# A change to a kernel

A Trainium2 kernel in Tile. Each change is traced through the code before it is run; then its result is given, and at the end why.

## The inputs

From the reference program:

~~~python
D_MODEL = 1024
BATCH = 1
SEQ = 1024
DEPTH = 2
N_MIXERS = 2
CONV_WIDTH = 31
POOL_WINDOWS = (2, 4, 8, 16)
N_POOL_GROUPS = len(POOL_WINDOWS)
POOL_GROUP_DIM = D_MODEL // N_POOL_GROUPS
D_FF = ((8 * D_MODEL // 3 + 255) // 256) * 256
N_ADA = 6
EPS = 1e-6
N_CONV_LAYERS = (DEPTH + 1) // 2
N_POOL_LAYERS = DEPTH // 2
kernel_name = "hybrid_conformer_conv_multiscale_pool_trunk"
_drawn_inputs = setup_inputs
def setup_inputs(seed: int = 0) -> dict:
    key = jax.random.key(seed)
    ks = iter(jax.random.split(key, 32))
    D, F = D_MODEL, D_FF
    nrm = lambda shape, s: jax.random.normal(next(ks), shape, jnp.float32) * s
    return {
        "x": nrm((BATCH, SEQ, D), 1.0),
        "c": nrm((BATCH, D), 1.0),
        "ada_w": nrm((DEPTH, D, N_ADA * D), 0.5 * D ** -0.5),
        "ada_b": nrm((DEPTH, N_ADA * D), 0.01),
        "norm_mix_g": 1.0 + nrm((DEPTH, D), 0.02),
        "norm_ffn_g": 1.0 + nrm((DEPTH, D), 0.02),
        "conv_w1": nrm((N_CONV_LAYERS, D, 2 * D), D ** -0.5),
        "conv_b1": nrm((N_CONV_LAYERS, 2 * D), 0.01),
        "conv_wdw": nrm((N_CONV_LAYERS, CONV_WIDTH, D), CONV_WIDTH ** -0.5),
        "conv_bdw": nrm((N_CONV_LAYERS, D), 0.01),
        "conv_ln_g": 1.0 + nrm((N_CONV_LAYERS, D), 0.02),
        "conv_ln_b": nrm((N_CONV_LAYERS, D), 0.01),
        "conv_w2": nrm((N_CONV_LAYERS, D, D), D ** -0.5),
        "conv_b2": nrm((N_CONV_LAYERS, D), 0.01),
        "pool_w": nrm((N_POOL_LAYERS, N_POOL_GROUPS, POOL_GROUP_DIM, POOL_GROUP_DIM), POOL_GROUP_DIM ** -0.5),
        "pool_ls": 1.0 + nrm((N_POOL_LAYERS, D), 0.02),
        "ffn_w_gate": nrm((DEPTH, D, F), D ** -0.5),
        "ffn_w_up": nrm((DEPTH, D, F), D ** -0.5),
        "ffn_w_down": nrm((DEPTH, F, D), F ** -0.5),
        "final_g": 1.0 + nrm((D,), 0.02),
    }
def setup_inputs(seed=0):
    import zlib
    import numpy as np
    out = dict(_drawn_inputs(seed))
    spreads = {}
    factors = {'ada_b': 2.817,
     'norm_mix_g': 3.078,
     'norm_ffn_g': 2.879,
     'conv_b1': 8.0,
     'conv_bdw': 5.308,
     'conv_ln_g': 3.871,
     'conv_ln_b': 8.0,
     'conv_b2': 5.964,
     'pool_ls': 4.758,
     'final_g': 2.836}
    for name, (base, spread) in spreads.items():
        noise = np.random.default_rng([zlib.crc32(name.encode()), seed]).standard_normal(out[name].shape)
        drawn = base * np.exp(spread * noise) if base else spread * noise
        out[name] = __import__('jax').numpy.asarray(drawn.astype(out[name].dtype))
    for name, factor in factors.items():
        out[name] = (out[name] * factor).astype(out[name].dtype)
    return out
~~~

## The kernel

This version passes the check below. Parts that the changes do not touch are left out, as marked.

~~~python
import math
from contextlib import ExitStack, contextmanager
import concourse.bass as bass
import concourse.tile as tile
from concourse import mybir
from concourse.masks import make_identity
from concourse._compat import with_exitstack
F32 = mybir.dt.float32
F32R = mybir.dt.float32r
I32 = mybir.dt.int32
AF = mybir.ActivationFunctionType
ALU = mybir.AluOpType
MUL, ADD, SUB = ALU.mult, ALU.add, ALU.subtract
P = 128
D = 1024
S = 1024
# ... lines 17 to 23 left out
PHALO = max(WINDOWS) - 1
# ... lines 25 to 39 left out
FIRST = 4
# ... lines 41 to 70 left out
PRICES = {
    "V": {"": (0.07, 0.00104, 0.06)},
    "G": {"": (0.15, 0.0026, 0.06), "tensor_scalar": (0.2, 0.0009, 0.06), "memset": (0.06, 0.0, 0.0), "tensor_copy": (0.2, 0.0, 0.0)},
# ... lines 74 to 79 left out
class Engine:
    def __init__(self, eng, key, clock, prices, order):
        self.eng, self.key, self.clock, self.prices, self.order = eng, key, clock, prices, order
        self.spent = 0.0
    def price(self, name, n, scalars=0):
        fixed, each, scalar = self.prices.get(name, self.prices[""])
# ... lines 86 to 97 left out
def trunk(ctx, tc, xT, c, vec, ada, adan, w1f, w1, wdg, w2, wgu, wdn, wpl, out):
    nc = tc.nc
    ctx.enter_context(tc.manual_schedule(engines={mybir.EngineType.PE}))
    clock = {"PE": 0.0, "V": 0.0, "G": 0.0, "S": 0.0}
    V_ = Engine(nc.vector, "V", clock, PRICES["V"], lambda i: order(i))
    G_ = Engine(nc.gpsimd, "G", clock, PRICES["G"], lambda i: order(i))
    S_ = Engine(nc.scalar, "S", clock, PRICES["S"], lambda i: order(i))
    engines = {"V": V_, "G": G_, "S": S_}
    last_mm = [None]
    behind = [False]
    edge = mybir.DependencyInfo(mybir.DependencyClass.NoSync, mybir.DependencyReason.DATA)
# ... lines 109 to 112 left out
    def order(ins):
        if behind[0] and last_mm[0] is not None:
            tc.add_manual_dep(ins.ins, last_mm[0], edge, reason="behind the products")
        return ins
    class Dma:
        def dma_start(self, *a):
            return order(nc.sync.dma_start(*a))
    sync = Dma()
    class SoftDma:
        def dma_start(self, *a):
            clock["G"] = max(clock["G"], clock["PE"]) + 0.9
            return order(nc.gpsimd.dma_start(*a))
    soft = SoftDma()
    last_load = [None]
    def load_next(dst, src):
        d = nc.sync.dma_start(dst, src)
        if last_load[0] is not None:
            tc.add_manual_dep(d.ins, last_load[0], edge, reason="loads in order")
# ... lines 131 to 139 left out
    slots = ctx.enter_context(tc.tile_pool(name="slots", bufs=KT))
    wts = ctx.enter_context(tc.tile_pool(name="wts", bufs=W_BUFS))
    raws = ctx.enter_context(tc.tile_pool(name="raws", bufs=RAW_BUFS))
    tmp = ctx.enter_context(tc.tile_pool(name="tmp", bufs=2))
    ps = ctx.enter_context(tc.tile_pool(name="ps", bufs=BANKS, space=bass.MemoryType.PSUM))
# ... lines 145 to 155 left out
        behind[0] = not t.urgent
        before = {k: engines[k].spent for k in "VG"}
        with tc.high_priority(offset=0 if t.urgent else -LATER):
            moved = t.step(e)
        behind[0] = False
# ... lines 161 to 214 left out
    TMPW = max(n for _, n in CHUNKS)
    def block(tag, name, dt=F32R):
        pool, bufs = (raws, RAW_BUFS if tag == "raw" else ADA_BUFS) if tag in ("raw", "ada") else (slots, KT if tag[0] == "h" else KT // 2)
        return pool.tile([P, 2, 512], dt, tag=tag, name=nm(name), bufs=bufs)
# ... lines 219 to 222 left out
        return slots.tile([P, 2, WSLOT], dt, tag=f"u{ch.i}", name=nm(name), bufs=KT // 2)
# ... lines 224 to 228 left out
        return ps.tile([P, 512], F32, tag="mm", name=nm(name))
    def spare_bank(name):
        return ps.tile([P, 512], F32, tag="ca", name=nm(name), bufs=2)
# ... lines 232 to 238 left out
    def temp(n, name="t", bufs=0):
        t = tmp.tile([P, TMPW], F32, tag=name if bufs else "t", name=nm(name), bufs=bufs or 4)
        return t[:, :n]
    def window(n, name):
        t = tmp.tile([P, PHALO + TMPW], F32, tag="win", name=nm(name), bufs=3)
        return t[:, :n]
# ... lines 245 to 261 left out
    crow = raws.tile([P, D], F32, tag="raw", name="crow")[0:1]
# ... lines 263 to 265 left out
    S_.activation(tmp.tile([P, 16], F32, tag="col0", name="first_act", bufs=1)[:, 0:1], ones[:, 0:1], AF.Silu)
# ... lines 267 to 282 left out
    scale_m, scale_f, gate_m, gate_f = (gains[:, i] for i in range(4))
# ... lines 284 to 286 left out
    st = {}
    def ada_dot(w, l, j, k):
        b = (l * 6 + j) * KT + k
        V_.scalar_tensor_tensor(w, w, 1.0, cact, op0=MUL, op1=MUL, accum_out=mod[:, b : b + 1])
    def ada_load(src, queue=sync):
# ... lines 292 to 316 left out
    def ada_gains(l, j, k, n, eng):
        b = (l * 6 + j) * KT + k
        m = mod[:, b : b + n]
        lk = l * KT + k
        if j in (1, 4):
# ... lines 322 to 324 left out
            eng.tensor_tensor(dst, dst, V(g, lk, n), op=MUL)
        elif j in (2, 5):
            dst = (gate_m if j == 2 else gate_f)[:, lk : lk + n]
            eng.tensor_scalar(dst, m, 1.0, None, op0=ADD)
            if j == 2 and l == 0:
                eng.tensor_tensor(gate_b, dst, V("conv_b2", k, n), op=MUL)
            if j == 2 and l % 2 == 1:
                eng.tensor_tensor(dst, dst, V("pool_ls", k, n), op=MUL)
    Q = D // 4
    def ada_columns(js):
        todo = [(j, k) for j in js for k in range(KT)]
        src = lambda j, k: adan[k, :, (j - 2) * D : (j - 1) * D]
        ws = [ada_load(src(*t)) for t in todo[:ADA_BUFS]]
        for i, (j, k) in enumerate(todo):
            yield "load"
# ... lines 340 to 344 left out
            clock["PE"] -= 1.3
            if i + ADA_BUFS < len(todo):
                ws.append(ada_load(src(*todo[i + ADA_BUFS])))
            if k == KT - 1 and (j != 3 or not held[0]):
                yield from columns_done(j, acc)
            elif k == KT - 1:
                held_back.append((j, acc))
    held, held_back = [False], []
    def columns_done(j, acc):
        rows = temp(Q)
        S_.copy(rows, acc[:, :Q])
# ... lines 356 to 364 left out
    def shift(l, j, k):
        b = (l * 6 + j) * KT + k
        return mod[:, b : b + 1]
    def load_weight(src, n=D, load=nc.sync.dma_start, summed=False):
        raw = raws.tile([P, D], F32, tag="raw", name=nm("raw"))[:, :n]
        dst = raw if len(src.shape) == 2 else raw.rearrange("p (a b) -> p a b", a=src.shape[1])
        load(dst, src)
        wt = wts.tile([P, 2, D], F32R, tag="w", name=nm("w"))
        S_.copy(wt[:, 0, :n], raw)
        if summed:
            S_.activation(wt[:, 1, :n], raw, AF.Copy, scale=-1.0)
            low = wt[:, 1, :n]
            order(nc.gpsimd.dma_start(low if len(src.shape) == 2 else low.rearrange("p (a b) -> p a b", a=src.shape[1]), src, accum_op=ADD))
            clock["G"] = max(clock["G"], clock["PE"]) + 1.0
            return wt
        (V_ if st.get("own") else either(n)).tensor_tensor(wt[:, 1, :n], raw, wt[:, 0, :n].bitcast(F32), op=SUB)
        if st.get("own"):
            lows[id(wt)] = V_.last.ins, wt
        return wt
    def products(out, wt, k, act, first, last, o=0, n=None, more=False):
        wk = slice(k * P, (k + 1) * P)
        for i, (wp, a) in enumerate(((0, 0), (0, 1), (1, 0))):
            cols = act[a][:, o : o + n] if n else act[a]
            matmul(out, wt[:, wp, wk], cols, start=first and i == 0, stop=last and i == 2, more=more)
    def rsqrt(v, y, t):
        V_.tensor_scalar(y.bitcast(I32), v.bitcast(I32), 1, None, op0=ALU.logical_shift_right)
        V_.tensor_scalar(y.bitcast(I32), y.bitcast(I32), -1, 0x5F3759DF, op0=MUL, op1=ADD)
        yield
        for _ in range(3):
            V_.tensor_tensor(t, v, y, op=MUL)
            yield
            V_.scalar_tensor_tensor(t, t, -0.5, y, op0=MUL, op1=MUL)
            yield
            V_.scalar_tensor_tensor(y, t, 1.5, y, op0=ADD, op1=MUL)
            yield
    def mean_rsqrt(acc, n, keep=False, when="stats", loose=False, early=False):
# ... lines 401 to 406 left out
        V_.tensor_scalar(v, v, EPS, None, op0=ADD)
# ... lines 408 to 411 left out
        done = V_.last.ins.name
        for ins in [] if loose else recent + (beside if early else []) + [lows[id(wt)][0] for wt in st.get("loaded", [])[1:] if id(wt) in lows]:
            tc.add_manual_dep(ins, done, edge, reason="behind the root")
        recent.clear()
        yield "spread" if loose else "root"
        r = spare_bank("rstd") if "taps_done" in st else bank("rstd")
# ... lines 418 to 422 left out
        held = temp(n, "ny", 2)
        S_.copy(held, r)
        return held
    def biased(ch):
        for k in range(KT):
            S_.activation(x[ch.i][k], x[ch.i][k], AF.Identity, bias=gate_b[:, k : k + 1])
    class Squares:
        def __init__(self, ch, psum=False):
            self.ch, self.acc, self.psum, self.waiting = ch, None, psum, []
        def square(self, k):
            ch = self.ch
            if k == 0:
                self.acc = sq = bank("acc") if self.psum else temp(ch.n, "acc", 2)
            else:
                sq = temp(ch.n)
                self.waiting.append(sq)
            S_.activation(sq, x[ch.i][k], AF.Square)
        def sum(self, last):
            was = self.acc
            if self.psum and last:
                self.acc = temp(self.ch.n, "acc", 2)
# ... lines 444 to 448 left out
    def sum_sq(srcs, n):
        acc = None
        for s in srcs:
            if acc is None:
                acc = temp(n, "acc", 2)
                S_.activation(acc, s, AF.Square)
            else:
                sq = temp(n)
                S_.activation(sq, s, AF.Square)
# ... lines 458 to 463 left out
        acc = yield from sum_sq(x[ch.i], ch.n)
# ... lines 465 to 471 left out
    def modulated(ch, l, ffn, h, rstd, k):
        lk = l * KT + k
        t = temp(ch.n)
        sc = (scale_f if ffn else scale_m)[:, lk : lk + 1]
        sh = shift(l, 3 if ffn else 0, k)
        V_.scalar_tensor_tensor(t, x[ch.i][k], sc, rstd, op0=MUL, op1=MUL)
        hi, lo = h[k]
        S_.activation(hi, t, AF.Identity, bias=sh)
        V_.scalar_tensor_tensor(lo, t, sh, hi.bitcast(F32), op0=ADD, op1=SUB)
    def norm(ch, l, ffn, key, keep=False, squares=None):
        blocks = [block(f"h{ch.i}", "h") for _ in range(KT)]
        h = st[key] = [(b[:, 0], b[:, 1]) for b in blocks]
        st["blocks", ch.i] = blocks
        if squares is not None:
            rstd = yield from mean_rsqrt(squares.acc, ch.n, keep, loose=ch.i and not l)
        else:
            rstd = yield from rms(ch, keep)
        quiet[0] = ffn and not l
        for k in range(KT):
            if k == HOLD_TAPS:
                quiet[0] = False
            modulated(ch, l, ffn, h, rstd, k)
            yield
    units = []
    def unit(emit, *weights):
        units.append((weights, emit))
    def direct(src):
        return lambda: load_weight(src)
    def run_units(cap, early):
# ... lines 501 to 504 left out
        def ahead(free):
            while queue and len(loaded) + used[0] - free < cap:
                src = queue.pop(0)
                loaded.append(src() if callable(src) else load_weight(src, summed=True))
# ... lines 509 to 532 left out
    def conv_glu(ch, p, ba, bg):
        u = st["u", ch.i, p]
        sg = temp(ch.n)
        S_.activation(sg, bg, AF.Sigmoid, bias=V("conv_b1", KT + p))
        if ch.i == 0 and PE_TAPS.get(p) == CW:
            V_.scalar_tensor_tensor(ba, ba, V("conv_b1", p), sg, op0=ADD, op1=MUL)
            pair = wpair(B, "us", F32R)
            hi, lo = st["us", p] = [pair[:, i, : ch.width] for i in range(2)]
            for part in (hi, lo):
                G_.memset(part[:, HALO - 2 : HALO].bitcast(F32), 0.0)
            S_.copy(hi[:, HALO:], ba)
            V_.tensor_tensor(lo[:, HALO:], ba, hi[:, HALO:].bitcast(F32), op=SUB)
            S_.copy(uhalo[:, p, :], ba[:, ch.n - HALO :])
            return
        V_.scalar_tensor_tensor(u[:, HALO:], ba, V("conv_b1", p), sg, op0=ADD, op1=MUL)
        if ch.i == 0:
            V_.scalar_tensor_tensor(uhalo[:, p, :], ba[:, ch.n - HALO :], V("conv_b1", p), sg[:, ch.n - HALO :], op0=ADD, op1=MUL)
    def conv_in(*todo, fine=4):
        def emit(take):
            got = {}
            for each in todo:
                if each is None:
                    finish(T["norm_b"])
                    continue
                ch, p = each
                conv_u(ch, p)
                wts = got.setdefault(p, [])
                b = [bank("a"), bank("g")]
                for i in range(2):
                    if len(wts) == i:
                        wts.append(take())
# ... lines 564 to 568 left out
                if ch.i == 0 and PE_TAPS.get(p, 0) < CW:
                    T["taps", 0, p] = Taps(A, p)
# ... lines 571 to 574 left out
        tiles = list(dict.fromkeys(e[1] for e in todo if e))
        unit(emit, *[w1[p, i] for p in tiles for i in range(2)])
    def split_u(p):
        u = st["u", 0, p][:, HALO - 2 : HALO - 2 + A.n]
        hi, lo = st["us", p] = pair("h0", "us")
        S_.copy(hi, u)
        either(A.n).tensor_tensor(lo, u, hi.bitcast(F32), op=SUB)
    def pe_taps(p):
        groups = tap_groups(p)
        us = []
        for i, js in enumerate(groups):
            def emit(take, i=i, js=js):
                if i == 0:
                    st["tap", p] = bank("tap")
                b, wt = st["tap", p], take()
                for q, j in enumerate(js):
# ... lines 591 to 593 left out
                    products(b[:, o:], wt, q, [v[:, c : c + A.n - o] for v in st["us", p]], j == groups[0][0], j == groups[-1][-1])
                    if q % 4 == 3:
                        pace()
                if i == len(groups) - 1:
                    if full:
                        S_.activation(st["u", 0, p][:, HALO:], b, AF.Identity, bias=V("conv_bdw", p))
                        st["taps", 0][p] = True
                    else:
                        T["taps", 0, p].other = b
            us.append((emit, wdg[sum(len(tap_groups(q)) for q in PE_TAPS if q < p) + i]))
        return us
    class Taps:
        def __init__(self, ch, p):
            self.ch, self.p, self.done, self.urgent = ch, p, False, False
            self.acc, self.part, self.other = None, None, None
            others = tap_groups(p) if ch.i == 0 and p in PE_TAPS else []
            self.todo, self.awaits = [j for j in range(CW - 1) if not any(j in js for js in others)], bool(others)
            tasks.append(self)
        def step(self, e):
# ... lines 613 to 618 left out
            if self.todo:
                if e == "V" and self.acc is None and sum(isinstance(t, Taps) and t.acc is not None for t in tasks) >= 2:
                    return False
                if e == "G":
                    if self.acc is None and self.part is None and sum(isinstance(t, Taps) and t.part is not None for t in tasks) >= 2:
# ... lines 624 to 627 left out
                if e == "V":
                    src = u[:, j : j + n]
                    if self.acc is None:
                        self.acc = spare_bank("ca")
                        V_.tensor_scalar(self.acc, src, w(j), V("conv_bdw", p), op0=MUL, op1=ADD)
                    else:
                        V_.scalar_tensor_tensor(self.acc, src, w(j), self.acc, op0=MUL, op1=ADD)
# ... lines 635 to 638 left out
                elif self.part is None:
                    self.part = window(n, "pa")
                    G_.tensor_scalar(self.part, u[:, j : j + n], w(j), 0.0, op0=MUL, op1=ADD)
                else:
                    pr = temp(n, "pr")
                    S_.activation(pr, u[:, j : j + n], AF.Copy, scale=w(j))
                    G_.tensor_tensor(self.part, self.part, pr, op=ADD)
# ... lines 646 to 649 left out
            if self.part is not None:
                V_.tensor_tensor(self.acc, self.part, self.acc, op=ADD)
            V_.scalar_tensor_tensor(d, d, w(CW - 1), self.acc, op0=MUL, op1=ADD)
# ... lines 653 to 659 left out
    def centred(vs, mean, n):
        held = temp(n, "ny", 2)
        S_.copy(held, mean)
        for k in range(KT):
            if k % 3 == 1:
                G_.tensor_tensor(vs[k], vs[k], held, op=SUB)
            else:
                V_.tensor_tensor(vs[k], vs[k], mean, op=SUB)
        yield
    def layer_norm_silu(ch):
        n = ch.n
        vs = [st["u", ch.i, k][:, HALO:] for k in range(KT)]
        acc = None
        for k in range(1, KT):
# ... lines 674 to 676 left out
            if k == KT - 1 or ch.i and acc is None:
                acc = temp(n, "acc", 2)
            elif acc is None:
# ... lines 680 to 682 left out
        if ch.i:
            calm[0], stretch[0] = True, 1.0
            clock["V"] = clock["G"] = clock["PE"]
        yield "soon" if ch.i else "stats"
        b = bank("mean")
        matmul(b, ones, acc, start=True, stop=True)
        if ch.i == 0:
            yield from centred(vs, b, n)
        else:
            for k in range(KT):
                V_.tensor_tensor(vs[k], vs[k], b, op=SUB)
                yield
        quiet[0] = not ch.i
        acc = yield from sum_sq([vs[k] for k in CENTRED], n)
        quiet[0] = False
        recent.clear()
        if ch.i == 0:
            for ins in beside:
                tc.add_manual_dep(ins, V_.last.ins.name, edge, reason="behind the sums")
            recent.extend(beside[2:])
            beside.clear()
        rstd = yield from mean_rsqrt(acc, n, when="settled" if ch.i else "stats", early=not ch.i)
        S_.activation(tmp.tile([P, 16], F32, tag="col0", name=nm("col"), bufs=1)[:, 0:1], acc[:, 0:1], AF.Silu)
        hv = [pair(f"h{ch.i}", "v") for _ in range(KT)]
        sws = []
        def low(k):
            (V_ if ch.i else (G_, V_)[k % 2]).tensor_tensor(hv[k][1], sws[k], hv[k][0].bitcast(F32), op=SUB)
        for k in range(KT):
            V_.tensor_tensor(vs[k], vs[k], rstd, op=MUL)
            sw = temp(n)
            sws.append(sw)
            S_.activation(sw, vs[k], AF.Silu, bias=V("conv_ln_b", k), scale=V("conv_ln_g", k))
            hi, lo = hv[k]
            if ch.i == 0 and k % 2 == 0:
                V_.tensor_copy(hi, sw)
            else:
                S_.copy(hi, sw)
            if ch.i == 0:
                low(k)
            elif k:
                low(k - 1)
            yield
        if ch.i:
            low(KT - 1)
        st["v", ch.i] = hv
    def conv_out(ch, squares, then=None):
# ... lines 729 to 731 left out
        def emit_of(ds):
            def emit(take):
                wts = [take() for _ in ds]
                bs = [bank("y") for _ in ds]
                for k in range(KT):
                    for wt, b in zip(wts, bs):
                        products(b, wt, k, st["v", ch.i][k], k == 0, k == KT - 1)
# ... lines 739 to 743 left out
        for ds in [(0, 1) if ch.i else (0,), *(() if ch.i else ((1,),)), *((d,) for d in range(2, KT))]:
            unit(emit_of(ds), *[direct(w2[d]) if ch.i and d > 1 else w2[d] for d in ds])
            if then is not None and ds[0] == 0:
                unit(then)
    def pool_h(ch, l):
# ... lines 749 to 755 left out
        rstd = yield from rms(ch, True)
        for k in range(KT):
            lk = l * KT + k
            t = temp(n)
            V_.scalar_tensor_tensor(t, x[ch.i][k], scale_m[:, lk : lk + 1], rstd, op0=MUL, op1=MUL)
            S_.activation(hp[k][:, PHALO : PHALO + n], t, AF.Identity, bias=shift(l, 0, k))
# ... lines 762 to 765 left out
    def pool_mixed(ch, k):
# ... lines 767 to 770 left out
        bufs = [window(end, "win") for _ in range(2 if w > 2 else 1)]
        cur, have, i = h, 1, 0
        while have < w:
            first = PHALO - (w - 2 * have)
            nxt = bufs[i % 2]
            either(n).tensor_tensor(nxt[:, first:end], cur[:, first:end], cur[:, first - have : end - have], op=ADD)
            cur, have, i = nxt, have * 2, i + 1
            yield
        f = PHALO
        if ch.i == 0:
            f = PHALO + w - 1
            head = cur[:, PHALO:f]
            G_.tensor_tensor(head, head, recip[:, : w - 1], op=MUL)
            G_.tensor_tensor(head, head, h[:, PHALO:f], op=SUB)
        V_.scalar_tensor_tensor(cur[:, f:end], cur[:, f:end], 1.0 / w, h[:, f:end], op0=MUL, op1=SUB)
        hi, lo = st["mx", ch.i, k] = pair(f"h{ch.i}", "mx")
        S_.copy(hi, cur[:, PHALO:end])
        yield
        V_.tensor_tensor(lo, cur[:, PHALO:end], hi.bitcast(F32), op=SUB)
    def pool_out(ch, l, pair, sq):
        def emit(take):
            wt = take()
            for gi in range(2):
                g = pair * 2 + gi
                for m in range(2):
                    d = g * 2 + m
                    b = output("y", True)
                    for kk in range(2):
                        products(b, wt, (gi * 2 + kk) * 2 + m, st["mx", ch.i, g * 2 + kk], kk == 0, kk == 1)
                    update(ch, d, b, gate_m, l)
                    sq[0].add(d)
                pace()
        unit(emit, direct(wpl[pair]))
    def update(ch, d, b, gate, l):
        xs = x[ch.i][d]
        V_.scalar_tensor_tensor(xs, b, gate[:, l * KT + d : l * KT + d + 1], xs, op0=MUL, op1=ADD)
    def split(t, dst, eng=None):
        S_.copy(dst[:, 0], t)
        (eng or either(t.shape[-1])).tensor_tensor(dst[:, 1], t, dst[:, 0].bitcast(F32), op=SUB)
    def quarter(l, fp, i, tag):
        raw = block(tag, "raw", F32).rearrange("p a b -> p (a b)")
        nc.sync.dma_start(raw, wgu[l, fp, i])
        return raw
    def two_banks(name):
        return bank(name), bank(name)
    def gated(l, i, f, g, u, kept=False):
        t = temp(512)
        S_.activation(t, g, AF.Silu)
        V_.tensor_tensor(t, u, t, op=MUL)
        both = block("u0", "g")
        split(t, both, V_ if kept else None)
        if kept:
            st["g", i, f] = both[:, 0], both[:, 1]
        else:
            soft.dma_start(gd[l][i][f], both.bitcast(F32))
    def head(l, fp, kept=False):
        bs = []
        def first(take):
            wt, h = take(), st["h", 0]
            bs.extend(two_banks("p"))
            r = block("ada", "r", F32)
            todo = [(o, j) for o in range(2) for j in range(4)]
            if fp == 0:
                todo.sort(key=lambda oj: oj[1])
            for o, j in todo:
                products(bs[o], wt, 4 * o + j, h[j], j == 0, j == 3, more=True)
                if j == 3:
                    S_.copy(r[:, o], bs[o])
                    pace()
            sync.dma_start(rd[l][fp], r)
        def second(take):
            wt, h = take(), st["h", 0]
            for o, b in enumerate(bs):
                for j in range(4):
                    products(b, wt, 4 * o + j, h[4 + j], False, j == 3, more=True)
                pace()
            gated(l, 0, 2 * fp, *bs, kept)
        def way(src, near):
            return direct(src) if near else src
        return (first, way(wgu[l, fp, 0], fp % ROUND < 2)), (second, way(wgu[l, fp, 1], fp % ROUND == 0))
    def in_turn(l, fps, kept=False, behind_it=None):
        for fp in fps:
            first, second = head(l, fp, kept)
            unit(*first)
            if behind_it:
                unit(*behind_it)
# ... lines 857 to 867 stand in the diff
        split(src, wt)
        lows[id(wt)] = V_.last.ins, wt
        return wt
    def joint_weights(l, fp):
        w = {}
# ... lines 873 to 895 stand in the diff
        def part(name, banks, after, again, before=None):
            def emit(take):
                if before is not None:
                    before()
                if not again:
# ... lines 901 to 907 stand in the diff
                    products(b, wt, 4 * o + j, h[j], j == 0 and not again, j == 3, more=True)
                    if j == 3:
                        after(o, b)
                        pace()
            return emit
        def load():
            c["r1"] = [tmp.tile([P, TMPW], F32, tag=tag, name=nm("r1"), bufs=2) for tag in ("acc", "ny")]
            for o, r in enumerate(c["r1"]):
                sync.dma_start(r, rd[l][fp][:, o])
        def after6(o, b):
            c["r2", o] = r = window(512, "r2")
            V_.tensor_tensor(r, c["r1"][o], b, op=SUB)
        def after5(o, b):
            c["r15", o] = r = temp(512)
            V_.tensor_tensor(r, b, c["r1"][o], op=ADD)
        def ended(r, i, f, op):
            def after(o, b):
                t = c["r1"][o] if r == "r1" else c[r, o]
                V_.tensor_tensor(t, b, t, op=op)
                c["c", o] = t
                if o:
# ... lines 929 to 943 stand in the diff
        for j in range(4):
            af = block("x0", "af", F32)
            for i, (hi, lo) in enumerate((st["h", 0][j], st["h", 0][4 + j])):
                V_.tensor_tensor(af[:, i], f(hi), f(lo), op=ADD)
            st["whole"].append(af)
            yield
    def combinations(l, squares):
        hb = st["hb"] = [block("h1", "hb", F32) for _ in range(4)]
        T = st["T"] = {name: {} for name in ("t1", "t2", "n3", "b22", "n4")}
        rstd = yield from mean_rsqrt(squares.acc, 512, when="later")
        lk = l * KT
        last, t2, af, both = [None], {}, st["whole"], {}
        def then(name, *args, **kw):
            d = getattr(V_, name)(*args, **kw)
# ... lines 958 to 973 stand in the diff
            T[name][j] = b[:, 0], b[:, 1]
# ... lines 975 to 1015 stand in the diff
        return [fs[i:j] for i, j in zip(cuts, cuts[1:])]
    def fetch(ch, l, fs, tag):
        def emit(take):
            for f in fs:
                t = block(tag, "g")
                sync.dma_start(t.bitcast(F32), gd[l][ch.i][f])
                st["g", ch.i, f] = t[:, 0], t[:, 1]
        return emit
    def down(ch, l, fs, then=()):
        def half(d0, wd):
            def kept(take, give):
                gs = [st["g", ch.i, f] for f in fs]
                last = len(gs) - 1
                todo = [range(4)] if not d0 else [range(2), range(2, 4)]
                for ds in todo:
                    bs = {d: bank("dn") for d in ds}
                    for i, g in enumerate(gs):
                        if not d0:
                            wd.append(take())
                        for d, b in bs.items():
                            products(b, wd[i], d0 + d, g, i == 0, i == last)
                            if i == last:
                                update(ch, d0 + d, b, gate_f, l)
                        if ds is todo[-1] and d0:
                            give()
                        pace()
            return kept
        wd = []
        unit(half(0, wd), *[direct(wdn[l, f]) if i or not (l == 0 and ch.i) else wdn[l, f] for i, f in enumerate(fs)])
        for emit in then:
            unit(emit)
        unit(half(4, wd))
    def ending(ch, l, fs):
        def scaled(k, o, n, rstd, eng):
            xs = xsub(ch, k, o, n)
            eng.tensor_tensor(xs, xs, rstd, op=MUL)
            if k % 2:
                (nc.scalar if k % 4 == 1 else nc.sync).dma_start(
                    out[:, k - 1 : k + 1, ch.t0 + o : ch.t0 + o + n], xp[ch.i][k // 2][:, :, o : o + n])
        def normed(o, n, acc, last):
            steps = mean_rsqrt(acc, n)
            for said in steps:
                if said in ("stats", "root"):
                    yield
                if said == "root":
                    break
            for k in range(KT):
                S_.activation(xsub(ch, k, o, n), xsub(ch, k, o, n), AF.Copy, scale=V("final_g", k))
            r = now(steps)
            held = temp(n, "ny", 2)
            S_.copy(held, r)
            with tc.high_priority(offset=0 if last else -LATER):
                for k in range(KT):
                    if k % 3 == 2 if last else k % 4 != 1:
                        scaled(k, o, n, held, G_)
                    else:
                        scaled(k, o, n, r, V_)
        def emit(take):
            wd = [take() for _ in fs]
            gs = [st["g", ch.i, f] for f in fs]
            behind_it = iter(())
            for s, (o, n) in enumerate(ENDS):
                acc = temp(n, "acc", 2)
                banks = {}
                for d in range(KT):
                    if d % 2 == 0:
                        banks = {q: bank("dn") for q in (d, d + 1)}
                        for i, (g, wt) in enumerate(zip(gs, wd)):
                            for q, b in banks.items():
                                products(b[:, :n], wt, q, g, i == 0, i == len(gs) - 1, o, n)
                    b = banks[d]
                    xs = xsub(ch, d, o, n)
                    V_.scalar_tensor_tensor(xs, b[:, :n], gate_f[:, l * KT + d : l * KT + d + 1], xs, op0=MUL, op1=ADD)
                    sq = temp(n) if d else acc
                    S_.activation(sq, xs, AF.Square)
                    if d:
                        V_.tensor_tensor(acc, acc, sq, op=ADD)
                    if d == 3:
                        next(behind_it, None)
                    pace()
                earlier, behind_it = behind_it, normed(o, n, acc, s == len(ENDS) - 1)
# ... lines 1097 to 1102 left out
    def final(ch):
        acc = yield from sum_sq(x[ch.i], ch.n)
        rstd = yield from mean_rsqrt(acc, ch.n, True)
        for k in range(KT):
            xs = x[ch.i][k]
            V_.scalar_tensor_tensor(xs, xs, V("final_g", k), rstd, op0=MUL, op1=MUL)
# ... lines 1109 to 1115 left out
    def square(k):
        sq = temp(A.n) if k else temp(A.n, "acc", 2)
        if k in ON_DVE:
            V_.tensor_tensor(sq, x[0][k], x[0][k], op=MUL)
        else:
            S_.activation(sq, x[0][k], AF.Square)
        squares.append(sq)
    for k in range(KT):
        square(k)
        if k == 2:
            for h in range(2):
                S_.activation(cact[:, h * 512 : h * 512 + 512], spread_c[h], AF.Silu, scale=float(D))
# ... lines 1128 to 1131 left out
    summed = V_.last.ins.name
    S_.activation(ccols[:, :, 0], V("c", 0, KT), AF.Silu)
# ... lines 1134 to 1142 left out
    tc.add_manual_dep(V_.last.ins, summed, edge, reason="behind the sums")
    rstd_p = now(mean_rsqrt(acc, A.n))
    rstd_last = V_.last.ins.name
    first_t = bank("t")
    h_a = st["h", 0] = [pair("h0", "h") for _ in range(KT)]
    fb = [bank("first") for _ in range(BANKS)] + [spare_bank("first") for _ in range(2 * FIRST - BANKS)]
    for k in range(KT + 1):
        if k < KT:
            if k:
                w = ada_pair(k)
                ada_dot(w[:, 1], 0, 1, k)
                if k > 1:
                    tc.add_manual_dep(V_.last.ins, t_last, edge, reason="behind the first norm")
                dots = [V_.last.ins]
        if k > 0:
            dot = V_.last.ins.name
            V_.scalar_tensor_tensor(h_a[k - 1][1], t, mod[:, k - 1 : k], h_a[k - 1][0].bitcast(F32), op0=ADD, op1=SUB)
            low_last = V_.last.ins.name
            if 1 < k < KT:
                tc.add_manual_dep(V_.last.ins, dot, edge, reason="the scalar engine's part takes that long")
            for q in range(2 * FIRST):
                products(fb[q], wt, q, h_a[k - 1], k == 1, k == KT)
        if k < KT:
            ada_dot(w[:, 0], 0, 0, k)
            tc.add_manual_dep(V_.last.ins, low_last if k else rstd_last, edge, reason="behind the first norm")
            if k == 1:
                tc.add_manual_dep(dots[0], low_last, edge, reason="behind the first values")
            V_.tensor_scalar(scale_m[:, k : k + 1], mod[:, KT + k : KT + k + 1], scale_b[:, k : k + 1], V("norm_mix_g", k), op0=ADD, op1=MUL)
            V_.tensor_scalar(mod[:, k : k + 1], mod[:, k : k + 1], V("ada_b", k), None, op0=ADD)
            t = temp(A.n) if k else first_t
            V_.scalar_tensor_tensor(t, x[0][k], scale_m[:, k : k + 1], rstd_a if k else rstd_p, op0=MUL, op1=MUL)
            t_last = V_.last.ins.name
            S_.activation(h_a[k][0], t, AF.Identity, bias=mod[:, k : k + 1])
            if k == 0:
                rstd_a = temp(A.n, "ny", 2)
                S_.copy(rstd_a, rstd_p)
            wt = load_weight(w1f[k], 2 * FIRST * P, load_next)
    for e in clock:
        clock[e] = max(clock.values())
    early = [load_weight(w1[FIRST, i], load=load_next) for i in range(2)]
# ... lines 1183 to 1188 left out
    T = {}
    def put(name, gen, urgent=False):
        def emit(take):
            T[name] = Task(gen(), urgent)
        unit(emit)
    def need(*names):
        unit(lambda take: finish(*(T[n] for n in names)))
    def taps(ch, *ps):
        def emit(take):
            for p in ps:
                T["taps", ch.i, p] = Taps(ch, p)
        unit(emit)
    def ada_need(*names):
        def emit(take):
            while not all(n in ada_done for n in names):
                forced[0] = True
                t = T["ada", names[0][0]]
# ... lines 1206 to 1210 left out
    def ada_first(take):
        T["ada", 0] = Task(ada_columns((2, 3)), False, 0)
        T["ada", 0].free = True
# ... lines 1214 to 1223 left out
    unit(lambda take: T.__setitem__("norm_b", Task(norm_first(), False, 0)))
# ... lines 1225 to 1227 left out
    some = range(KT - 1 - SHARE, KT)
# ... lines 1229 to 1237 left out
    unit(lambda take: finish(T["ada", 0]))
    unit(lambda take: finish(*(T["taps", 0, p] for p in range(KT) if PE_TAPS.get(p, 0) < CW)))
    def ada_second(take):
        T["ada_f"] = Task(ada_columns((4, 5)), False, 0)
        T["ada_f"].free = True
# ... lines 1243 to 1251 left out
    def scale_done(take):
        forced[0] = True
        while (0, 4) not in ada_done:
            step(T["ada_f"], "V")
        forced[0] = False
    unit(scale_done)
    unit(lambda take: T.__setitem__("norm_a", Task(norm(A, 0, True, ("h", 0), squares=sq_a), True)))
# ... lines 1259 to 1262 left out
    def at_feed_forward(take):
        stretch[0] = STRETCH
        G_.prices = {**PRICES["G"], "": (0.15, 0.0021, 0.06)}
    unit(at_feed_forward)
    unit(lambda take: T.__setitem__("ln_b", Task(layer_norm_silu(B), False, 0)))
    def downs(ch, l, fs, tag, inserted={}, ready=False):
# ... lines 1269 to 1271 left out
        for i, g in enumerate(groups):
            then = (fetch(ch, l, groups[i + 1], tag),) if i + 1 < len(groups) else ()
            down(ch, l, g, then)
            if i in inserted:
                inserted[i]()
    def heads(l, n, first):
        for r in range(ROUNDS[l]):
            fps = range(r * ROUND, (r + 1) * ROUND)
            in_turn(l, fps, True)
            if r == 0:
                first()
            down(A, l, [2 * q for q in fps])
        if l:
            unit(lambda take: x_out(A))
            put("whole", lambda: whole(l))
# ... lines 1287 to 1289 left out
        first, second = head(l, n - 1)
        unit(*first)
        return second
    def all_joint(l, n, first=None, behind_it=None):
        unit(lambda take: x_out(B))
        need("whole")
        unit(lambda take: T.__setitem__("comb", Task(combinations(l, st["sq"]), True)))
# ... lines 1297 to 1299 left out
        for fp in range(NP):
            joint(l, fp)
            if fp == 0:
                unit(lambda take: x_in(A))
                if first is not None:
                    first()
            if fp == NP - 2:
                unit(fetch(A, l, fours(rest)[0], "h1"))
        return rest
    def conv_b():
        need("ln_b")
        sq_b = Squares(B, True)
        def spilled(take):
            x_out(A)
            T["whole"] = Task(whole(0))
        conv_out(B, sq_b, spilled)
        unit(lambda take: st.__setitem__("sq", sq_b))
    def first_head():
        unit(lambda take: finish(T["ada_f"]))
# ... lines 1319 to 1324 left out
    rest = all_joint(0, HEADS[0], lambda: unit(lambda take: T.__setitem__(("ada", 1), ada_task(1, range(6)))), half_head)
# ... lines 1326 to 1330 left out
    downs(A, 0, rest, "h1", {0: lambda: unit(lambda take: x_in(B))}, True)
# ... lines 1332 to 1336 left out
    def pool_end(ch):
        need(("pool", ch.i))
        sq = []
        unit(lambda take: sq.append(Squares(ch)))
        for q in range(2):
            pool_out(ch, 1, q, sq)
        if ch.i == 0:
            ada_need((1, 3), (1, 4), (1, 5))
            unit(lambda take: T.__setitem__("norm_a", Task(norm(A, 1, True, ("h", 0), True, squares=sq[0]), True)))
        else:
            unit(lambda take: st.__setitem__("sq", sq[0]))
    downs(B, 0, list(range(NF)), "h1", {0: lambda: pool_start(A), 4: lambda: pool_end(A)})
# ... lines 1349 to 1354 left out
    downs(A, 1, rest, "h1", {0: lambda: unit(lambda take: x_in(B))}, True)
    downs(B, 1, list(range(NF - ENDING)), "h1", {0: lambda: put("final_a", lambda: final(A))})
    unit(fetch(B, 1, list(range(NF - ENDING, NF)), "h1"))
# ... lines 1358 to 1360 left out
def kernel(x, c, ada_w, ada_b, norm_mix_g, norm_ffn_g, conv_w1, conv_b1, conv_wdw, conv_bdw, conv_ln_g,
# ... lines 1362 to 1372 left out
    t1 = tiles(np.asarray(conv_w1)[0], 2 * KT)
# ... lines 1374 to 1383 left out
    arrays = {
        "xT": A(np.asarray(x)[0].T.reshape(KT, P, len(CHUNKS), -1).transpose(2, 1, 0, 3)),
        "c": A(c),
        "vec": A(vec.T),
        "ada": A(np.asarray(ada_w).transpose(0, 2, 1).reshape(DEPTH * 6 * KT, P, D)),
        "adan": A(np.asarray(ada_w)[0, :, 2 * D :].reshape(KT, P, 4 * D)),
        "w1f": A(np.stack([t1[:FIRST], t1[KT : KT + FIRST]], axis=1).reshape(2 * FIRST, P, KT, P).transpose(2, 1, 0, 3).reshape(KT, P, -1)),
        "w1": A(np.stack([t1[:KT], t1[KT:]], axis=1)),
# ... lines 1392 to 1399 left out
    for name, a in arrays.items():
        feed[f"in_{name}_dram"] = a
        args.append(nc.dram_tensor(f"in_{name}_dram", a.shape, mybir.dt.from_np(a.dtype), kind="ExternalInput").ap())
    args.append(nc.dram_tensor("out_0_dram", (P, KT, S), F32, kind="ExternalOutput").ap())
# ... lines 1404 to 1408 left out
~~~

## The check

Each version is built for the chip and then run in the instruction-level simulator with its race detector on. The run must end, and the outputs must be finite and agree with the reference within bounds. A version can fail by a data race, a semaphore race, a deadlock, NaN or inf, wrong values, a read of memory that it has not written, or a refusal by the build. The simulator fills memory that was never written with NaN and refuses most reads of bytes that still belong to an earlier tile. Tile gives a tile its slot at its first write; tiles of one tag take their slots in the order in which the code first writes them, while other ready work may be reordered; a deadlock over slots is found when the kernel is built.

## Change 1, to the kernel above

~~~diff
--- before.py
+++ after.py
@@ -857,11 +857,15 @@
             behind_it = second
         if behind_it:
             unit(*behind_it)
-    def combined(src, summed=False):
+    def combined(src, summed=False, late=False):
         wt = wts.tile([P, 2, D], F32R, tag="w", name=nm("w"))
         if summed:
             S_.copy(wt[:, 0], src)
+            if late:
+                st.setdefault("casts", []).append(S_.last.ins)
             S_.activation(wt[:, 1], src, AF.Copy, scale=-1.0)
+            if late:
+                st["casts"].append(S_.last.ins)
             order(nc.gpsimd.dma_start(wt[:, 1], src, accum_op=ADD))
             clock["G"] = max(clock["G"], clock["PE"]) + 0.9
             return wt
@@ -873,23 +877,28 @@
         def added(i, src):
             order(nc.gpsimd.dma_start(w[i], wgu[l, fp, src], accum_op=ADD))
             clock["G"] = max(clock["G"], clock["PE"]) + 0.9
+        def loads():
+            for i in (0, 3, 2, 1) if fp else (2, 0, 3, 1):
+                w[i] = quarter(l, fp, i, "u1")
+            added(*((0, 2) if fp else (2, 3)))
+            added(*((2, 3) if fp else (0, 2)))
         def s2():
-            for i in (0, 3, 2, 1):
-                w[i] = quarter(l, fp, i, "u1")
-            added(0, 2)
-            added(2, 3)
+            if fp:
+                loads()
             w[4] = block("u0", "s2", F32).rearrange("p a b -> p (a b)")
             either(D).tensor_tensor(w[4], w[0], w[3], op=ADD)
             return combined(w[4])
         def s1():
+            if fp == 0:
+                loads()
             return combined(w[2], fp == 0)
         def s3():
-            return combined(w[0], fp == 0)
+            return combined(w[0], fp == 0, True)
         def s4():
             either(D).tensor_tensor(w[1], w[1], w[4], op=ADD)
             return combined(w[1], fp == 0)
         def a22():
-            return combined(w[3], fp == 0)
+            return combined(w[3], fp == 0, True)
         return s2, s1, s3, s4, a22
     def joint(l, fp):
         c = {}
@@ -901,7 +910,7 @@
                     c[banks] = two_banks(banks)
                 wt, h = take(), st["T"][name]
                 todo = [(o, j) for o in range(2) for j in range(4)]
-                if fp == 0:
+                if fp == 0 and name != "n4":
                     todo.sort(key=lambda oj: oj[1])
                 for o, j in todo:
                     b = c[banks][o]
@@ -929,15 +938,17 @@
                     gated(l, i, f, c["c", 0], t)
             return after
         s2, s1, s3, s4, a22 = joint_weights(l, fp)
-        if fp == 0:
-            unit(third)
-        unit(part("t2", "a", after6, False, load), s2)
-        unit(part("t1", "e", after5, False), s1)
-        if fp == 0:
-            unit(last_two)
-        unit(part("n3", "a", ended("r15", 1, 2 * fp + 1, SUB), True), s3)
-        unit(part("b22", "e", ended("r2", 1, 2 * fp, ADD), True), s4)
-        unit(part("n4", "a", ended("r1", 0, 2 * fp + 1, SUB), True), a22)
+        t2 = part("t2", "a", after6, False, load if fp else None)
+        t1 = part("t1", "e", after5, False, None if fp else load)
+        n3 = part("n3", "a", ended("r15", 1, 2 * fp + 1, SUB), True)
+        b22 = part("b22", "e", ended("r2", 1, 2 * fp, ADD), True)
+        n4 = part("n4", "a", ended("r1", 0, 2 * fp + 1, SUB), True)
+        if fp:
+            order_of = ((t2, s2), (t1, s1), (n3, s3), (b22, s4), (n4, a22))
+        else:
+            order_of = ((t1, s1), (pure,), (t2, s2), (third,), (b22, s4), (n3, s3), (n4, a22))
+        for each in order_of:
+            unit(*each)
     def whole(l):
         f = lambda v: v.bitcast(F32)
         st["whole"] = []
@@ -958,16 +969,10 @@
             if last[0] is not None:
                 tc.add_manual_dep(d.ins, last[0], edge, reason="in this order")
             last[0] = d.ins.name
-        def normed(j):
-            for k in (4 + j, j):
-                t = hb[j][:, k // 4]
-                then("scalar_tensor_tensor", t, x[1][k], scale_f[:, lk + k : lk + k + 1], rstd, op0=MUL, op1=MUL)
-                S_.activation(t, t, AF.Identity, bias=shift(l, 3, k))
-        def sums(j):
-            then("tensor_tensor", af[j][:, 0], af[j][:, 0], hb[j][:, 0], op=SUB)
-            t2[j] = window(512, "t2") if j < 3 else temp(512)
-            then("tensor_tensor", t2[j], af[j][:, 0], hb[j][:, 1], op=ADD)
-            high("t2", j, t2[j], "h1")
+        def normed(k):
+            t = hb[k % 4][:, k // 4]
+            then("scalar_tensor_tensor", t, x[1][k], scale_f[:, lk + k : lk + k + 1], rstd, op0=MUL, op1=MUL)
+            S_.activation(t, t, AF.Identity, bias=shift(l, 3, k))
         def high(name, j, t, tag):
             both[name, j] = b = block(tag, name)
             S_.copy(b[:, 0], t)
@@ -975,41 +980,50 @@
         def low(name, j, t):
             b = both[name, j]
             then("tensor_tensor", b[:, 1], t, b[:, 0].bitcast(F32), op=SUB)
-        normed(0)
-        normed(1)
-        sums(0)
         for j in range(4):
-            if j < 2:
-                normed(j + 2)
-            low("t2", j, t2[j])
-            if j < 3:
-                sums(j + 1)
-            if j == 2:
-                for i in range(4):
-                    high("t1", i, af[i][:, 0], "x1")
-                then("tensor_tensor", af[0][:, 1], af[0][:, 1], t2[0], op=SUB)
-                then("tensor_tensor", af[1][:, 1], af[1][:, 1], t2[1], op=SUB)
+            normed(j)
+        for j in range(4):
+            then("tensor_tensor", af[j][:, 0], af[j][:, 0], hb[j][:, 0], op=SUB)
+            high("t1", j, af[j][:, 0], "x1")
         for j in range(4):
             low("t1", j, af[j][:, 0])
-            if j < 2:
-                then("tensor_tensor", af[j + 2][:, 1], af[j + 2][:, 1], t2[j + 2], op=SUB)
-        st["chain"] = last[0]
+        for j in range(4):
+            normed(4 + j)
+        for j in range(4):
+            t2[j] = window(512, "t2") if j < 3 else temp(512)
+            then("tensor_tensor", t2[j], af[j][:, 0], hb[j][:, 1], op=ADD)
+            high("t2", j, t2[j], "h1")
+        for ins in st.get("casts", ()):
+            tc.add_manual_dep(ins, S_.last.ins.name, edge, reason="behind the first two")
+        st["casts"], st["t2"], st["then"] = [], t2, then
+        for j in range(4):
+            low("t2", j, t2[j])
         yield
     def parted(name, j, t, tag):
         both = block(tag, name)
-        split(t, both, V_)
+        S_.copy(both[:, 0], t)
+        S_.activation(both[:, 1], t, AF.Copy, scale=-1.0)
+        order(nc.gpsimd.dma_start(both[:, 1], t, accum_op=ADD))
+        clock["G"] = max(clock["G"], clock["PE"]) + 0.9
         st["T"][name][j] = both[:, 0], both[:, 1]
+    def pure(take):
+        then, hb, af = st["then"], st["hb"], st["whole"]
+        for j in range(4):
+            b = block("h0", "b22")
+            S_.copy(b[:, 0], hb[j][:, 1])
+            then("tensor_tensor", b[:, 1], hb[j][:, 1], b[:, 0].bitcast(F32), op=SUB)
+            st["T"]["b22"][j] = b[:, 0], b[:, 1]
+        for j in range(4):
+            then("tensor_tensor", af[j][:, 1], af[j][:, 1], st["t2"][j], op=SUB)
+            parted("n4", j, af[j][:, 1], "h0")
     def third(take):
-        hb = st["hb"]
+        then, hb = st["then"], st["hb"]
         for j in range(4):
-            d = V_.tensor_tensor(hb[j][:, 0], hb[j][:, 0], hb[j][:, 1], op=SUB)
-            tc.add_manual_dep(d.ins, st["chain"], edge, reason="behind the first two")
-            parted("n3", j, hb[j][:, 0], "h0")
-    def last_two(take):
+            then("tensor_tensor", hb[j][:, 0], hb[j][:, 0], hb[j][:, 1], op=SUB)
         for j in range(4):
-            parted("b22", j, st["hb"][j][:, 1], "h0")
-        for j in range(4):
-            parted("n4", j, st["whole"][j][:, 1], "h1")
+            hi, lo = st["T"]["n3"][j] = [hb[j][:, 1 - i].bitcast(F32R) for i in range(2)]
+            S_.copy(hi, hb[j][:, 0])
+            then("tensor_tensor", lo, hb[j][:, 0], hb[j][:, 1], op=SUB)
     def fours(fs):
         n = -(-len(fs) // GROUP)
         cuts = [-(-len(fs) * i // n) for i in range(n + 1)]
~~~

### Trace

**1. The diff, in order.**
- `combined` gains `late`, which records two scalar casts in `st["casts"]`. Tag "w".
- `joint_weights` moves the four quarter loads (tag "u1") into `loads()`, which s1 calls when fp is 0. Order 2, 0, 3, 1.
- `part`: n4 keeps the unsorted product order when fp is 0.
- `joint`: for fp 0 the units become t1, `pure`, t2, `third`, b22, n3, n4. `load` (tags "acc", "ny") moves to t1.
- `combinations`: new vector order. t1 blocks (tag "x1") are written before the second half of hb (tag "h1") is formed.
- `parted`: the low part now comes from a scalar copy and an accumulating DMA.
- `pure`, `third`: b22 and n4 go to "h0"; n3 is built inside hb.

**2. Weight loads for fp 0.** s1 is taken before s2, so `loads()` runs in s1. It issues `added(2, 3)` (w[2] += quarter 3), then `added(0, 2)`. s1 reads w[2] after its addition. s2 then reads w[0] and w[3] for w[4]. The unit order takes s4 (w[1], w[4]) before s3 (w[0]) and a22 (w[3]), and all are defined by then. For fp 1 and up, `loads()` runs in s2, which is first. The order is right in both cases.

**3. r1 loading.** For fp 0, `load` is `before` of t1, whose `after5` reads `c["r1"]`. t2's `after6` comes later. `r15 = e + r1` and `r2 = r1 - a` are both formed before n3, b22 and n4. Bank "a" is made by t2 and "e" by t1. b22 uses "e" and n3 uses "a", each with `again`. For fp 0, b22 ends first: `ended("r2", 1, 2 * fp, ADD)` stores `c["c", o]`, and n3 then stores its own. Closed as far as the lines between `if o:` and `gated` are printed.

**4. n3 in place.** `hi, lo = ... hb[j][:, 1 - i]` gives hi = hb[j][:, 1] and lo = hb[j][:, 0]. Could this destroy b22's source? `pure` has already read hb[j][:, 1] into its own block, and the first loop of `third` takes the difference before the copy overwrites it. Then lo = difference − hi, written element on element at equal addresses. Tile tracks the write after read. The values are right.

**5. Slots of "h0" and "h1".** `block` gives "h" tags KT slots. KT is D / P = 8, which agrees with the `reshape(KT, P, ...)` of the input. "h1" holds hb (4) and t2 (4), which is 8. "h0" takes b22 (4) and n4 (4) after the norm's eight blocks, whose readers include `whole`. The final `fetch` into "h1" waits for t2 or hb of the last joint; the old layout also filled all eight, with t2 and n4. No shortage appears here.

**6. Slots of "x1".** `high("t1", j, af[j][:, 0], "x1")` takes `block("x1", ...)`. The tag starts with neither "h" nor "raw" nor "ada", so `bufs` is KT // 2 = 4. Each block is [P, 2, 512]. x of a chunk is kept in pairs: `ending` stores `out[:, k - 1 : k + 1, ...]` from `xp[ch.i][k // 2]`, so k = 0, 1 share block 0, 2, 3 block 1, 4, 5 block 2 and 6, 7 block 3. Question: are the four slots free when t1 asks for them?

The creation of `xp` is in left-out lines. The printed lines still point at tags "x0" and "x1": af uses "x0" right after `x_out(A)` and before `x_in(A)`; t1 uses "x1" after `x_out(B)` and before `x_in(B)`. These are the spill pairs that lend the x slots. `x_out(B)` does not by itself end the use of the x[1] tiles, because `normed` still reads `x[1][k]`.

**7. The old order by hand.** normed(j) read k = 4 + j and j. normed(0), normed(1), then normed(2) and normed(3) at j = 0 and 1. The t1 copies came at j = 2, after all eight reads of x[1]. All four blocks were then free.

**8. The new order by hand.** `then` ties every vector instruction behind the previous one: `tc.add_manual_dep(d.ins, last[0], ...)`. The chain is:
- normed(0) to normed(3): read x[1][0..3], blocks 0 and 1.
- Four subtractions on af, each followed by the scalar copy `S_.copy(b[:, 0], t)` of t1.
- `low("t1", 0)` to `low("t1", 3)`: each reads `b[:, 0]` of its block.
- normed(4) to normed(7): read x[1][4..7], blocks 2 and 3.

t1 block 0 takes a slot after normed(0) and (1), and block 1 after normed(2) and (3). t1 block 2 needs a third slot. The remaining two belong to x blocks 2 and 3, whose last readers include normed(4) to normed(7).

**9. Following it round.** The scalar copy of t1 block 2 is its first write and waits for a release of x block 2 or 3. That release waits for normed(4), (5) or (6), (7). normed(4) is chained behind low("t1", 3), which is behind low("t1", 2), which reads the value that the waiting copy would write. The circle closes. Could the scheduler run normed(4) earlier? The manual edge forbids it, since normed uses `then` and `last[0]` is by then the name of low("t1", 3). Could t1 use a slot outside the four? `bufs` in `block` is 4 for this tag. Could x be read from a copy? `normed` names `x[1][k]` itself, and `x_in(B)` is put only after the joint units and the first group of `downs(A, 0, ...)`.

**10. `casts`.** s3 and a22 of fp 0 put their casts into the list. `combinations` sets casts already listed behind the last t2 copy, then empties the list. If layer 0's casts are listed after that point, layer 1's `combinations` would put old instructions behind new ones. That depends on `run_units` and its left-out lines; no conclusion.

**11. `parted`.** The scalar copy gives the high part and the second slice gets −t; the Pool-queue DMA adds t there. That yields t minus the high part, if −t is rounded by the F32R write. `combined` with `summed` has the same form: Copy with scale −1.0 written as F32R rounds to −hi, and the addition gives t − hi. The source is float32 and the destination F32R, and the Trainium skill's DMA page assigns casting and accumulating DMAs to GpSimd, which issues this one. Closed.

**12. Weighing.** Steps 2 to 5 and 11 close. Step 10 stays open and is only possible. Step 9 holds on every schedule given that x[1] lives in the four "x1" slots, which the pairing and the spill order support: two free slots, four wanted, and the reads that free the other two chained behind the wanted blocks. It is met when slots are assigned during the build, so the forecast is a deadlock found there.

Verdict before the run: it deadlocks (chance of passing: 8 in 100).

### Result

The version deadlocked.

~~~text
DeadlockException: Deadlock detected!
Tile r1_818_5234 (needed by I-5236, InstDMACopy from kernel.py::119) is waiting for a slot of tag 'ny' of pool 'tmp' (bufs=2); all of that tag's slots are held by r1_750_4790, r1_788_5033.
Tile x_783_5024 (needed by I-5025, InstDMACopy from kernel.py::119) is waiting for a slot of tag 'x0' of pool 'slots' (bufs=4); all of that tag's slots are held by af_683_4335, af_684_4338, af_689_4375, af_690_4378.
Tile raw_1079_7012 (needed by I-7013, InstDMACopy from kernel.py::371) is waiting for a slot of tag 'raw' of pool 'raws' (bufs=3); all of that tag's slots are held by raw_1063_6894, raw_1069_6929, raw_1074_6970.
Tile r1_817_5233 (needed by I-5235, InstDMACopy from kernel.py::119) is waiting for a slot of tag 'acc' of pool 'tmp' (bufs=2); all of that tag's slots are held by r1_749_4789, r1_787_5032.
Tile raw_756_4825 (needed by I-4826, InstDMACopy from kernel.py::812) is waiting for a slot of tag 'u1' of pool 'slots' (bufs=4); all of that tag's slots are held by raw_718_4579, raw_719_4581, raw_720_4583, raw_755_4823.
Tile t1_725_4635 (needed by I-4636, InstTensorCopy from kernel.py::94) is waiting for a slot of tag 'x1' of pool 'slots' (bufs=4); all of that tag's slots are held by t1_723_4629, t1_724_4632, x_7_85, x_8_86.
Tile e_751_4793 (needed by I-4795, InstMatmult from kernel.py::112) is waiting for a slot of tag 'mm' of pool 'ps' (bufs=6); all of that tag's slots are held by p_662_4174, p_663_4175, p_712_4529, p_713_4530, p_739_4684, p_740_4685.
If the tiles on a line above must be live at the same time, raise bufs= for their tag or give some of them another tag.
  line 1418, in kernel: with tile.TileContext(nc, schedule_with_timeline_sim=True) as tc:
~~~

## Trying a fix

Step 9 found the main fault: t1_725 is the waiting third block of "x1", held by t1_723, t1_724 and x blocks x_7_85 and x_8_86. The other lines likely follow from it. Step 10's open point is mended too: t1_723 is named just after raw_718 to raw_720, so layer 0's late casts are likely listed after the list is emptied.

~~~diff
--- before.py
+++ after.py
@@ -863,8 +863,8 @@
             S_.copy(wt[:, 0], src)
             if late:
-                st.setdefault("casts", []).append(S_.last.ins)
+                st.setdefault(late, []).append(S_.last.ins)
             S_.activation(wt[:, 1], src, AF.Copy, scale=-1.0)
             if late:
-                st["casts"].append(S_.last.ins)
+                st[late].append(S_.last.ins)
             order(nc.gpsimd.dma_start(wt[:, 1], src, accum_op=ADD))
             clock["G"] = max(clock["G"], clock["PE"]) + 0.9
@@ -894,10 +894,10 @@
             return combined(w[2], fp == 0)
         def s3():
-            return combined(w[0], fp == 0, True)
+            return combined(w[0], fp == 0, ("casts", l))
         def s4():
             either(D).tensor_tensor(w[1], w[1], w[4], op=ADD)
             return combined(w[1], fp == 0)
         def a22():
-            return combined(w[3], fp == 0, True)
+            return combined(w[3], fp == 0, ("casts", l))
         return s2, s1, s3, s4, a22
     def joint(l, fp):
@@ -987,14 +987,14 @@
             high("t1", j, af[j][:, 0], "x1")
         for j in range(4):
+            normed(4 + j)
+        for j in range(4):
             low("t1", j, af[j][:, 0])
-        for j in range(4):
-            normed(4 + j)
         for j in range(4):
             t2[j] = window(512, "t2") if j < 3 else temp(512)
             then("tensor_tensor", t2[j], af[j][:, 0], hb[j][:, 1], op=ADD)
             high("t2", j, t2[j], "h1")
-        for ins in st.get("casts", ()):
+        for ins in st.get(("casts", l), ()):
             tc.add_manual_dep(ins, S_.last.ins.name, edge, reason="behind the first two")
-        st["casts"], st["t2"], st["then"] = [], t2, then
+        st["t2"], st["then"] = t2, then
         for j in range(4):
             low("t2", j, t2[j])
~~~

normed(4) to normed(7) now follow only the four subtractions, which need no t1 block, so the last two x blocks fall free and t1_725 gets a slot. The low parts come afterwards. A cast can be tied only behind its own layer's t2 copies. What remains is a second cycle that the first hid, in "h0", "t" or the weight slots, or a tolerance miss from the new low parts. Passing is more likely than not. Chance of passing: 72 in 100.

The patched version was refused by the build.

~~~text
DOES NOT COMPILE: [INTERNAL_ERROR] [NCC_INLA001] Unhandled exception with message: === BIR verification failed ===
Reason: Instruction output is consumed by FP32r matmult I-4951 but is not rounded to FP32r
Instruction: I-4620
Opcode: TensorScalarPtr
Instruction Source: (TensorScalarPtr: I-4620)Source Kernel "kernel:"File "kernel.py",line 94
Output index: 0
Argument AP:
Access Pattern: [[1024,128],[1,512]]
Offset: 0
Memory Location: {hb_708_4525}@SB<0,93792>(128x4096)#Internal DebugInfo: <hb_708_4525||[128, 2, 512]>
[cut]
~~~

### A second try, on top of the first

The slot deadlock is gone: the build now reaches BIR verification, and a fault that it hid shows. FP32r matmult I-4951 consumes memory that I-4620, a TensorScalarPtr, writes unrounded. The location is hb_708_4525 at offset 0: hb[0][:, 0], which normed fills as F32. The change set this off in `third`, which builds n3 inside hb through `.bitcast(F32R)`; step 4 checked the values only. The later rounded write does not satisfy the verifier, and rounding normed's output would lose the low part. So n3 needs its own F32R blocks. "h1" has 8 slots, filled by hb (4) and t2 (4), so hb must be let go first. af[j][:, 0] is spent once t1's low parts and t2's sums have read it, so it can take the difference. The message is cut; `third` holds the only printed slip of this kind.

~~~diff
--- before.py
+++ after.py
@@ -1018,11 +1018,12 @@
             parted("n4", j, af[j][:, 1], "h0")
     def third(take):
-        then, hb = st["then"], st["hb"]
+        then, hb, af = st["then"], st["hb"], st["whole"]
         for j in range(4):
-            then("tensor_tensor", hb[j][:, 0], hb[j][:, 0], hb[j][:, 1], op=SUB)
+            then("tensor_tensor", af[j][:, 0], hb[j][:, 0], hb[j][:, 1], op=SUB)
         for j in range(4):
-            hi, lo = st["T"]["n3"][j] = [hb[j][:, 1 - i].bitcast(F32R) for i in range(2)]
-            S_.copy(hi, hb[j][:, 0])
-            then("tensor_tensor", lo, hb[j][:, 0], hb[j][:, 1], op=SUB)
+            b = block("h1", "n3")
+            hi, lo = st["T"]["n3"][j] = b[:, 0], b[:, 1]
+            S_.copy(hi, af[j][:, 0])
+            then("tensor_tensor", lo, af[j][:, 0], hi.bitcast(F32), op=SUB)
     def fours(fs):
         n = -(-len(fs) // GROUP)
~~~

Each n3 block is F32R and has only rounded writers. Its slot comes from hb, whose last readers are `pure` and the four differences, all ahead of the first n3 copy, so no circle forms. "h1" stays at 8 blocks and no space is added. af is held a little longer, still before x_in(A) needs "x0". The remaining risks are another verifier refusal behind the cut and the values of the accumulated low parts, neither yet run. Chance of passing: 82 in 100.

The patched version passed the check.

The run confirms that the moved reads of x[1] and the separate n3 blocks pass the build and the check; nothing was run on a chip. It cures both faults and gives up n3 inside hb. The cast lists keyed by layer rest on left-out lines, and no run tested them alone. "follow only the four subtractions" is too narrow: `then` puts normed(0) to normed(3) ahead as well.

## Why change 1 failed

The first rule comes from the build's message and the code: a slot is free only after its tile's last use, and a tile that waits needs at least one slot whose last use does not depend on it. Before the change, the t1 copies stood at `j == 2`, after all eight reads of x[1].

The second rule comes from the build's refusal: the output of an instruction such as this TensorScalarPtr, when an FP32r matmult consumes it, must be written rounded to FP32r. A `.bitcast(F32R)` changes how the bytes are read, not how they were written, and a rounded write over the same bytes later did not satisfy the verifier. Before the change, `parted` gave n3 its own block from `block(tag, name)`, whose default type is F32R, so the F32 values in hb were never matmul operands.

On a chip. The build stops while the instructions are being ordered, so no program exists and nothing reaches a chip.

The trace in hindsight. Steps 8 and 9 decided the deadlock, and they hold. Step 6 rested on left-out lines for where x[1] is created; x_7_85 and x_8_86 under tag 'x1' settle that. Step 10's doubt about casts listed too late is not settled by the runs, since the patched version keys the lists by layer. Step 4 followed the values of the in-place n3 and did not ask in which type hb had been written; the build refused that form, so step 12 was wrong to count step 4 as closed. Step 11's form of `parted` is in the patched version, which passed.

To carry over. When a reordering moves a tile's first write earlier under a shared tag, list the last use of every tile then holding a slot and check that a slot comes free without waiting for the new tile, whether through a manual edge, through data or through an engine's queue order. When an FP32r matmul operand is a bitcast of an older tile, check in which type that tile was written: the build can refuse an output that is not rounded to FP32r, as it did here.
